# A change to a kernel

A Trainium2 kernel in raw Bass. Each change is traced through the code before it is run; then its result is given, and at the end why.

## The inputs

From the reference program:

~~~python
D_MODEL = 1024
BATCH = 1
SEQ = 256
DEPTH = 2
GRID_W = 64
CTX_LEN = 256
CHUNK = 128
Q_BLOCK = 128
ROPE_THETA = 10000.0
EPS = 1e-6
A_GROUPS = 4
A_GROUP_DIM = 128
A_WIDTH = A_GROUPS * A_GROUP_DIM
B_HEADS = 4
B_KV_HEADS = 2
B_HEAD_DIM = 128
B_Q_WIDTH = B_HEADS * B_HEAD_DIM
B_KV_WIDTH = B_KV_HEADS * B_HEAD_DIM
AB_IN_WIDTH = 2 * A_WIDTH + B_Q_WIDTH + 2 * B_KV_WIDTH
AB_OUT_WIDTH = A_WIDTH + B_Q_WIDTH
C_HEADS = 8
C_Q_RANK = 384
C_KV_RANK = 256
C_NOPE = 128
C_ROPE = 64
C_V = 128
D_FF = 2816
N_EXPERTS = 8
TOP_K = 2
D_FF_EXPERT = 3584
kernel_name = 'hybrid_gmlp_gqa_mla_moe_diffusion_trunk'
_drawn_inputs = setup_inputs
def setup_inputs(seed: int = 0) -> dict:
    key = jax.random.key(seed)
    keys = iter(jax.random.split(key, 40))
    f32 = jnp.float32
    def normal(shape, scale):
        return jax.random.normal(next(keys), shape, f32) * scale
    def gain(shape):
        return 1.0 + normal(shape, 0.02)
    ne = (DEPTH + 1) // 2
    no = DEPTH // 2
    return {
        'x': normal((BATCH, SEQ, D_MODEL), 1.0),
        'c': normal((BATCH, D_MODEL), 1.0),
        'ctx': normal((BATCH, CTX_LEN, D_MODEL), 1.0),
        'c_ctx': normal((D_MODEL,), 1.0),
        'ada_w': normal((DEPTH, D_MODEL, 6 * D_MODEL), 0.5 * D_MODEL ** -0.5),
        'ada_b': normal((DEPTH, 6 * D_MODEL), 0.02),
        'g_pre_mix': gain((DEPTH, D_MODEL)),
        'g_post_mix': gain((DEPTH, D_MODEL)),
        'g_pre_ffn': gain((DEPTH, D_MODEL)),
        'g_post_ffn': gain((DEPTH, D_MODEL)),
        'ab_w_in': normal((ne, D_MODEL, AB_IN_WIDTH), D_MODEL ** -0.5),
        'a_norm_g': gain((ne, A_WIDTH)),
        'a_ws': normal((ne, A_GROUPS, CHUNK, CHUNK), CHUNK ** -0.5),
        'a_bs': normal((ne, A_GROUPS, CHUNK), 0.02),
        'b_qnorm_g': gain((ne, B_HEAD_DIM)),
        'b_knorm_g': gain((ne, B_HEAD_DIM)),
        'ab_w_out': normal((ne, AB_OUT_WIDTH, D_MODEL), AB_OUT_WIDTH ** -0.5),
        'ffn_w_in': normal((ne, D_MODEL, 2 * D_FF), D_MODEL ** -0.5),
        'ffn_w_out': normal((ne, D_FF, D_MODEL), D_FF ** -0.5),
        'mla_w_dq': normal((no, D_MODEL, C_Q_RANK), D_MODEL ** -0.5),
        'mla_qnorm_g': gain((no, C_Q_RANK)),
        'mla_w_uq': normal((no, C_Q_RANK, C_HEADS * (C_NOPE + C_ROPE)), C_Q_RANK ** -0.5),
        'mla_w_dkv': normal((no, D_MODEL, C_KV_RANK + C_ROPE), D_MODEL ** -0.5),
        'mla_kvnorm_g': gain((no, C_KV_RANK)),
        'mla_w_ukv': normal((no, C_KV_RANK, C_HEADS * (C_NOPE + C_V)), C_KV_RANK ** -0.5),
        'mla_w_o': normal((no, C_HEADS * C_V, D_MODEL), (C_HEADS * C_V) ** -0.5),
        'moe_router': normal((no, D_MODEL, N_EXPERTS), D_MODEL ** -0.5),
        'moe_w_in': normal((no, N_EXPERTS, D_MODEL, 2 * D_FF_EXPERT), D_MODEL ** -0.5),
        'moe_w_out': normal((no, N_EXPERTS, D_FF_EXPERT, D_MODEL), D_FF_EXPERT ** -0.5),
    }
def setup_inputs(seed=0):
    import zlib
    import numpy as np
    out = dict(_drawn_inputs(seed))
    spreads = {}
    factors = {'g_pre_mix': 2.855,
     'g_post_mix': 2.866,
     'g_post_ffn': 5.996,
     'a_norm_g': 3.491,
     'a_bs': 3.044,
     'b_qnorm_g': 8.0,
     'b_knorm_g': 7.067,
     'mla_qnorm_g': 6.852,
     'mla_kvnorm_g': 3.679}
    for name, (base, spread) in spreads.items():
        noise = np.random.default_rng([zlib.crc32(name.encode()), seed]).standard_normal(out[name].shape)
        drawn = base * np.exp(spread * noise) if base else spread * noise
        out[name] = jnp.asarray(drawn.astype(out[name].dtype))
    for name, factor in factors.items():
        out[name] = (out[name] * factor).astype(out[name].dtype)
    return out
~~~

## The kernel

This version passes the check below. Parts that the changes do not touch are left out, as marked.

~~~python
from contextlib import ExitStack
import numpy as np
import concourse.bass as bass
from concourse import mybir
ALU = mybir.AluOpType
ACT = mybir.ActivationFunctionType
AXX = mybir.AxisListType.X
F32 = mybir.dt.float32
F32R = mybir.dt.float32r
BF16 = mybir.dt.bfloat16
I32 = mybir.dt.int32
U32 = mybir.dt.uint32
P = 128
D = 1024
KD = D // P
# ... lines 16 to 18 left out
NB = NTOK // P
LB = SEQ // P
GRID_W = 64
EPS = 1e-6
HD = 128
CROPE = 64
CQ, CKV = 384, 256
D_FF = 2816
NE = 8
D_FFE = 3584
UNIT = 2048
RAW = 6
SPL = 3
FCH = 512
NCH = D_FFE // FCH
# ... lines 34 to 46 stand in the diff
C_EPS, C_I8 = 1280, 1281
C_D8 = 1289
C_N = 1298
def constants():
# ... lines 51 to 55 left out
    row, col = (tok // GRID_W).astype(np.float32), (tok % GRID_W).astype(np.float32)
    for width, c0, s0 in ((HD, C_CB, C_SB), (CROPE, C_CC, C_SC)):
# ... lines 58 to 70 left out
def trunk(nc, x, c, ctx, c_ctx, ada_w, ada_b, g_pre_mix, g_post_mix, g_pre_ffn, g_post_ffn,
# ... lines 72 to 75 left out
    with es:
        def sb(name, shape, dt=F32):
            return es.enter_context(nc.sbuf_tensor(name, shape, dt))
        def sem(name):
            return es.enter_context(nc.semaphore(name))
        raw = [sb(f"raw{i}", [P, UNIT]) for i in range(RAW)]
        high = [sb(f"high{i}", [P, UNIT], F32R) for i in range(SPL)]
        low = [sb(f"low{i}", [P, UNIT], F32R) for i in range(SPL)]
# ... lines 84 to 87 left out
        K = sb("K", [P, C_N])
        mixc = sb("mixc", [P, 1280])
        vec = sb("vec", [P, 192])
        modall = sb("modall", [P, 96, 2])
        gcol = sb("gcol", [P, 32])
# ... lines 93 to 100 stand in the diff
        gg_dram = nc.dram_tensor("gg_scratch", [6, D], F32).ap()
        ident = K[:, C_ID:C_ID + P]
        xn = work[:, 0:LB * D].rearrange("p (b d) -> p b d", b=LB)
        raw_loaded = [sem(f"raw_loaded{i}") for i in range(RAW)]
# ... lines 105 to 126 stand in the diff
        def pool_low(pool, n, it=0, width=UNIT):
            split_low(pool, n, it, 0, width // 2)
        def unit_ready(pe, n, it=0):
            m = makers(n)
            pe.wait_ge(low_made[n % SPL], m * (n // SPL + 1) + it * (2 * m))
        def halves(n, a, width=UNIT):
            return [t[n % SPL][:, 0:width].rearrange("p (a n) -> p a n", a=a) for t in (high, low)]
        def product(pe, o, sh, sl, mh, ml, start, stop):
            pe.matmul(o, sh, mh, start=start, stop=False)
            pe.matmul(o, sh, ml, start=False, stop=False)
            return pe.matmul(o, sl, mh, start=False, stop=stop)
        ahk = ah[:, :].rearrange("p (k t) -> p k t", k=KD)
        alk = al[:, :].rearrange("p (k t) -> p k t", k=KD)
        modv = modall[:, :, :].rearrange("p (l a k) s -> p l a k s", l=2, a=6)
        modc = modv.rearrange("p l (w t) k s -> p l w t k s", w=2)
        rows = [work[:, 8192:8704], mixc[:, 0:512]]
# ... lines 143 to 148 left out
        HID = work[:, 0:22 * 512].rearrange("p (f t) -> p f t", f=22)
# ... lines 150 to 176 left out
        sgf = tmp[:, :].rearrange("p (a n) -> p a n", a=2)
# ... lines 178 to 182 left out
        xgh, xgl = (t[:, 0:1024].rearrange("p (k t) -> p k t", k=KD) for t in (ah, al))
        hth, htl = (t[:, 1024:2048].rearrange("p (a t) -> p a t", a=2) for t in (ah, al))
# ... lines 185 to 191 stand in the diff
                g_done u_done silu_made hid_made fd_high fd_ready
                c_copied c_turned c_scaled c_high c_ready kr_ready kr_turned kr_copied
# ... lines 194 to 198 left out
            s[name] = sem(name)
        PRE = [(NB, 0, 0), (NB, 0, 1), (NB, 1, 0), (LB, 1, 1)]
        pre = [{n: sem(f"pre{i}_{n}") for n in "diag turned scaled act_scaled high low pool_low".split()} for i in range(4)]
# ... lines 202 to 205 left out
        att = [{n: sem(f"att{i}_{n}") for n in "scored bias exp p turned pt o high low".split()} for i in range(2)]
# ... lines 207 to 216 left out
        def pre_act(act, i):
            nb, layer, place = PRE[i]
# ... lines 219 to 230 left out
        def pre_act_chunks(act, i):
            nb, layer, place = PRE[i]
# ... lines 233 to 249 left out
        def low_ready(eng, i, k):
            eng.wait_ge(pre[i]["pool_low" if k % 2 else "low"], k // 2 + 1)
# ... lines 252 to 260 left out
        def pre_dve(dve, i, link):
            nb, layer, place = PRE[i]
# ... lines 263 to 270 left out
        def pre_dve_chunks(dve, i):
            nb, layer, place = PRE[i]
# ... lines 273 to 419 left out
        def att_dve(dve, a, link, between=None):
            m = att[a]
            n = ATT[a]["n"]
            def peak(i):
# ... lines 424 to 426 left out
                dve.tensor_scalar(sc[:, NBI + i:NBI + i + 1], sc[:, MX + i:MX + i + 1], -ATT[a]["scale"], None,
                                  ALU.mult).then_inc(m["bias"], 1)
            def norm(i):
# ... lines 430 to 433 left out
                dve.tensor_scalar(p, p, sc[:, REC + i:REC + i + 1], None, ALU.mult).then_inc(m["p"], 1)
            def lower(h):
                dve.wait_ge(m["high"], h + 1)
                dve.tensor_tensor(att_out(a, h, (alk, ocl)), PS[:, 4 + h % 2, 0:256],
                                  att_out(a, h, (ahk, och)).bitcast(F32), ALU.subtract).then_inc(m["low"], 1)
            for i in range(n + 3):
# ... lines 440 to 442 left out
                    norm(i - 1)
                if i >= 3 and (i - 3) % 2 == 1:
# ... lines 445 to 469 stand in the diff
        fin, fout = rows_of(ffn_w_in[0]), rows_of(ffn_w_out[0])
        wdq, wdkv, wuq, wukv, wo = (rows_of(w[0]) for w in (mla_w_dq, mla_w_dkv, mla_w_uq, mla_w_ukv, mla_w_o))
        MLA_W = [4 * CQ] * 2 + [4 * (CKV + CROPE)] * 2 + [1536] * 3 + [2048] * 2 + [2048] * 4
# ... lines 473 to 482 left out
        NV = NE
# ... lines 484 to 490 left out
        def _(sp):
            sp.dma_start(K[:, :], consts).then_inc(s["consts_loaded"], 16)
            pk, pb = tmp[:, 0:P], tmp[:, P:2 * P]
            for r, n, src in ((0, 8, c[0].rearrange("(k p) -> k p", p=P)), (8, 8, c_ctx.rearrange("(k p) -> k p", p=P)),
# ... lines 495 to 497 left out
                              (51, 2, mla_kvnorm_g[0].rearrange("(k p) -> k p", p=P)), (53, 4, a_bs[0]),
                              (57, 16, g_post_mix.rearrange("l (k p) -> (l k) p", p=P)),
# ... lines 500 to 533 stand in the diff
                load_unit(sp, N_MLA + j, mla_src(j))
            def visit(v, e):
                wi, wo_ = rows_of(moe_w_in[0, e]), rows_of(moe_w_out[0, e])
                def up(n, it, col):
# ... lines 538 to 550 left out
            sp.wait_ge(s["route_ready"], 1)
            with sp.Fori(0, NLATE) as j:
                some, e = late_expert(sp, j)
# ... lines 554 to 562 stand in the diff
                sp.dma_start(out[0, b * P:(b + 1) * P, :], X[:, b, :]).then_inc(s["out_stored"], 16)
            sp.wait_ge(s["out_stored"], 16 * LB)
        @block.gpsimd
        def _(pool):
# ... lines 567 to 587 stand in the diff
            for n in range(N_MLA + 2, N_MOE):
                unit(n)
# ... lines 590 to 595 left out
            first = next(n for n in range(N_MOE, N_MOE + 3) if n % SPL == SPL - 1)
# ... lines 597 to 601 left out
            with pool.Fori(0, NLATE) as j:
# ... lines 603 to 607 left out
                with pool.Else():
                    pool.wait_ge(low_made[SPL - 1], 2 * (first // SPL) + (j + NV) * (4 * NCH))
                    pool.sem_inc(low_made[SPL - 1], 2 * NCH)
            res_pool(pool, 3)
        @block.scalar
        def _(act):
            for b, src in enumerate((x[0], ctx[0])):
                act.dma_start(X[:, 2 * b:2 * b + 2, :], src.rearrange("(b p) d -> p b d", p=P)).then_inc(s["x_loaded"], 16)
            act.dma_start(anb, a_norm_g[0].partition_broadcast(P)).then_inc(s["mixc_loaded"], 16)
            act.dma_start(qgb, b_qnorm_g[0].partition_broadcast(P)).then_inc(s["mixc_loaded"], 16)
            act.dma_start(kgb, b_knorm_g[0].partition_broadcast(P)).then_inc(s["mixc_loaded"], 16)
# ... lines 619 to 637 stand in the diff
                act.wait_ge(unit_used, end)
                for b in range(NB):
                    src = PS[:, (ch % 2) * 4 + b, :]
                    if ch < 2:
                        act.activation((U, V)[ch][:, b, :], src, ACT.Gelu_apprx_tanh).then_inc(s["gelu_made"], 1)
                    else:
                        act.activation((Q, KV)[ch - 2][:, b, :], src, ACT.Copy).then_inc(s[("q_copied", "kv_copied")[ch - 2]], 1)
            def gates_out(i, n, bank):
                act.wait_ge(s["gate_turned"], i + 1)
                act.activation(grow[0:8 * n, :], PS[0:8 * n, bank, 0:P], ACT.Copy).then_inc(s["gate_rows"], 1)
                act.wait_ge(s["gate_rows"], i + 1)
                act.dma_start(gg_dram[4 * i:4 * i + n].rearrange("g (k p) -> (g k) p", p=P), grow[0:8 * n, :]).then_inc(s["gg_stored"], 16)
            def qk_move(h):
                act.wait_ge(s["qk_turned"], h + 1)
                act.activation(qT[:, h, :] if h < 4 else kT[:, h - 4, :], PS[:, 6 + h % 2, :], ACT.Copy).then_inc(s["qk_ready"], 1)
# ... lines 653 to 657 left out
            for g in range(4):
                act.wait_ge(s["cat_turned"], g + 1)
                act.activation(ahk[:, g, :], PS[:, 2 + g, :], ACT.Copy).then_inc(s["cat_high"], 1)
# ... lines 661 to 666 left out
            split_high(act, N_ABOUT + 3)
            for n in range(N_FIN, N_FIN + 2):
                split_high(act, n)
            res_act(act, 0, ps_rows, (unit_used, N_ABOUT + 4))
# ... lines 671 to 699 stand in the diff
                act.activation(fh[:, f % 4, :], HID[:, f, :], ACT.Copy).then_inc(s["fd_high"], 1)
            for f in range(4):
                hidden_high(f)
            split_high(act, N_FOUT + 2)
            for d in range(10):
                act.wait_ge(unit_used, N_FOUT + d + 1)
# ... lines 706 to 717 left out
            act.wait_ge(unit_used, N_MLA + 2)
# ... lines 719 to 729 left out
            for k in range(5):
                act.wait_ge(s["c_scaled"], k + 1)
                dst = cqh[:, k, :] if k < 3 else ckh[:, k - 3, :]
# ... lines 733 to 746 left out
            for j in range(16):
                act.wait_ge(*((s["kv_done"], j + 1) if j < 15 else (unit_used, N_MLA + 9)))
                dst = knT[:, j, :] if j < 8 else V1[:, (j - 8) // 2, ((j - 8) % 2) * 512:((j - 8) % 2 + 1) * 512]
# ... lines 750 to 808 left out
            with act.Fori(0, NLATE) as j:
# ... lines 810 to 817 left out
                with act.Else():
                    act.wait_ge(high_made, N_MOE + v * VISIT)
                    act.sem_inc(high_made, VISIT)
# ... lines 821 to 825 left out
        def _(dve):
            class Link:
                n = 0
                def __call__(self, ins):
                    ins.then_inc(s["dve_step"], 1)
# ... lines 831 to 843 stand in the diff
                link(dve.tensor_tensor(v, v, bias, ALU.add))
            def gain_scale(l, w):
                g = vec[:, 16 + 16 * w + 8 * l:24 + 16 * w + 8 * l].unsqueeze(2).broadcast_to([P, KD, 2])
                return dve.scalar_tensor_tensor(out=scol[:, l, w, :, :], in0=modc[:, l, w, 1, :, :], scalar=1.0,
                                                in1=g, op0=ALU.add, op1=ALU.mult)
            def gates(l, streams):
                for w in range(2):
                    for st in range(streams):
# ... lines 852 to 871 stand in the diff
                v = t.rearrange("p (h a s f) -> p h a s f", a=2, s=2, f=f)
# ... lines 873 to 882 left out
            def mean_squares(v, groups):
                for h0 in range(0, groups, 8):
                    sq = tmp[:, :].rearrange("p (g d) -> p g d", g=8)
# ... lines 886 to 900 stand in the diff
            dve.wait_ge(s["gelu_made"], 8)
# ... lines 902 to 908 stand in the diff
            dve.tensor_tensor(V, V, anb.unsqueeze(1).broadcast_to([P, NB, 512]), ALU.mult).then_inc(s["vn_ready"], 1)
# ... lines 910 to 940 left out
            dve.tensor_scalar(sc[:, 96:104], sc[:, 96:104], 1.0 / P, EPS, ALU.mult, ALU.add).then_inc(s["gn_ms"], 1)
# ... lines 942 to 957 left out
            for n in range(N_FIN, N_FIN + 2):
                vector_low(dve, n)
            res_dve(dve, 0, ps_rows, lambda b: GG[:, b // LB, :], link)
# ... lines 961 to 996 stand in the diff
            link(gain_scale(1, 0))
            gain_scale(1, 1).then_inc(s["cols_ready"], 1)
# ... lines 999 to 1061 left out
            LOG, BEST, IDX, OH, SUMS, LATE = 0, 16, 192, 208, 34, 36
# ... lines 1063 to 1078 left out
            first, second = (rs[:, OH + 16 * t:OH + 16 * t + 16].rearrange("p (b e) -> p b e", b=LB) for t in range(2))
# ... lines 1080 to 1187 left out
            with dve.Fori(0, NLATE) as j:
# ... lines 1189 to 1193 left out
                with dve.Else():
                    for sl in range(SPL):
                        m = makers(sl)
                        before = m * len([n for n in range(N_MOE) if n % SPL == sl])
                        dve.wait_ge(low_made[sl], before + v * (2 * NCH * m))
                        dve.sem_inc(low_made[sl], 2 * NCH)
# ... lines 1200 to 1206 left out
        def _(pe):
            pe.wait_ge(s["consts_loaded"], 16)
            pe.wait_ge(s["pack_loaded"], 16 * 10)
# ... lines 1210 to 1252 stand in the diff
                    wh, wl = halves(u, 4)
# ... lines 1254 to 1261 stand in the diff
                                low_ready(pe, 0, kk)
# ... lines 1263 to 1269 stand in the diff
                if b >= 2:
                    pe.wait_ge(s["gated"], b - 1)
# ... lines 1272 to 1288 left out
            pe.transpose(PS[0:32, 0, 0:P], gcol[:, 0:32], ident).then_inc(s["gate_turned"], 1)
# ... lines 1290 to 1298 left out
            pe.wait_ge(att[0]["low"], 8)
            pe.wait_ge(s["cat_low"], 4)
            for j in range(4):
                u = N_ABOUT + j
                unit_ready(pe, u)
                wh, wl = halves(u, 2)
                for b in range(NB):
                    for k in range(2):
                        kk = 2 * j + k
                        for hf in range(2):
                            last = product(pe, PS[:, 2 * b + hf, :], ahk[:, kk, b * P:(b + 1) * P], alk[:, kk, b * P:(b + 1) * P],
                                           wh[:, k, hf * 512:(hf + 1) * 512], wl[:, k, hf * 512:(hf + 1) * 512],
                                           kk == 0, kk == KD - 1)
                    if j == 3 and b < NB - 1:
# ... lines 1313 to 1343 stand in the diff
                unit_ready(pe, u)
                wh, wl = halves(u, 2)
# ... lines 1346 to 1355 left out
                last.then_inc(unit_used, 1)
            pre_pe(pe, 2)
            pe.wait_ge(s["gate_cols"], 2)
            pe.transpose(PS[0:16, 3, 0:P], gcol[:, 0:16], ident).then_inc(s["gate_turned"], 1)
            for j in range(4):
# ... lines 1361 to 1364 left out
                wh, wl = halves(u, 4, MLA_W[j])
# ... lines 1366 to 1386 left out
            for b in range(LB):
                for k in range(3):
                    wh, wl = (t[:, :, HD:HD + CROPE] for t in uq[k])
                    last = product(pe, PS[:, b, :], cqh[:, k, b * P:(b + 1) * P], cql[:, k, b * P:(b + 1) * P], wh, wl, k == 0, k == 2)
                last.then_inc(s["qr_done"], 1)
            for h in range(8):
                if h >= 4:
                    pe.wait_ge(s["qn_moved"], h - 3)
                for k in range(3):
                    wh, wl = (t[:, h, 0:HD] for t in uq[k])
# ... lines 1397 to 1418 left out
            for j in range(16):
                if j >= 6:
                    pe.wait_ge(s["kv_moved"], j - 5)
                for k in range(2):
                    if j < 8:
                        wh, wl = (t[:, j, 0:HD] for t in ukv[k])
                        last = product(pe, PS[:, j % 6, :], wh, wl, ckh[:, k, :], ckl[:, k, :], k == 0, k == 1)
                    else:
                        b, hf = (j - 8) // 2, (j - 8) % 2
                        wh, wl = (t[:, 4 * hf:4 * hf + 4, HD:2 * HD] for t in ukv[k])
# ... lines 1429 to 1436 left out
            for j in range(4):
                u = N_MLA + 9 + j
                unit_ready(pe, u)
                wh, wl = halves(u, 2)
# ... lines 1441 to 1475 left out
            def up(n, it, par, parts=(0, 1)):
                for gu in parts:
                    for kh in range(2):
                        u = n + 2 * gu + kh
                        unit_ready(pe, u, it)
                        wh, wl = halves(u, 4)
# ... lines 1482 to 1579 left out
~~~

## The check

Each version is built for the chip and then run in the instruction-level simulator with its race detector on. The run must end, and the outputs must be finite and agree with the reference within bounds. A version can fail by a data race, a semaphore race, a deadlock, NaN or inf, wrong values, a read of memory that it has not written, or a refusal by the build. The simulator fills memory that was never written with NaN and refuses most reads of bytes that still belong to an earlier tile.

## Change 1, to the kernel above

~~~diff
--- before.py
+++ after.py
@@ -34,13 +34,20 @@
 TOP = 2
 NLATE = TOP * SEQ // (P + 1)
 VISIT = NCH * 6
-N_ABIN = [8, 18, 28, 30]
-N_ADA = [0, 10, 20]
-N_ABOUT = 32
-N_FIN = 36
-N_FOUT = 82
+N_ABIN = [0, 2, 4, 6]
+N_ABOUT = 8
+N_FIN = 12
+N_FOUT = N_FIN + 22
 N_MLA = N_FOUT + 11
 N_MOE = N_MLA + 13
+N_ADA = 48
+ADA_AFTER = [2, 2, 2, 2] + [1] * 16 + [0, 0]
+ORDER = "a" * 6 + "m" + "a" * 6 + "m" + "aaaam" * 2 + "aaaa" + "m" * 8
+ORDER += "".join("mm" + "a" * (ADA_AFTER[2 * j] + ADA_AFTER[2 * j + 1]) for j in range(11)) + "m" * 24
+ADA_DONE = [f for f in range(20) if sum(ADA_AFTER[:f + 1]) % 8 == 0]
+RAW_M = [u for u, kind in enumerate(ORDER) if kind == "m"]
+RAW_A = [u for u, kind in enumerate(ORDER) if kind == "a"]
+assert len(RAW_M) == N_MOE and len(RAW_A) == N_ADA
 C_ID, C_TRI, C_IOTA = 0, 128, 256
 C_CB, C_SB = 512, 768
 C_CC, C_SC = 1024, 1152
@@ -93,8 +100,7 @@
         grow = sb("grow", [32, P])
         scol = sb("scol", [P, 2, 2, KD, 2])
         sc = sb("sc", [P, 160])
-        sil = sb("sil", [P, 2, KD])
-        act4 = sb("act4", [P, KD, 4], F32R)
+        act2 = sb("act2", [P, KD, 32])
         late = sb("late", [P, 2, NE], I32)
         work = sb("work", [P, 11 * 1024])
         PS = es.enter_context(nc.psum_tensor("PS", [P, 8, 512], F32))
@@ -105,22 +111,39 @@
         high_made = sem("high_made")
         low_made = [sem(f"low_made{i}") for i in range(SPL)]
         unit_used = sem("unit_used")
+        ada_used = sem("ada_used")
+        def slot(n):
+            return RAW_M[n] if n < N_MOE else n + N_ADA
+        def raw_free(sp, u, it=0):
+            if u < RAW:
+                return
+            if u - RAW < len(ORDER) and ORDER[u - RAW] == "a":
+                sp.wait_ge(ada_used, RAW_A.index(u - RAW) + 1)
+            else:
+                n = RAW_M.index(u - RAW) if u - RAW < len(ORDER) else u - RAW - N_ADA
+                m = makers(n)
+                sp.wait_ge(low_made[n % SPL], m * (n // SPL + 1) + it * (2 * m))
         def load_unit(sp, n, src, it=0):
-            if n >= RAW:
-                m = makers(n)
-                sp.wait_ge(low_made[n % SPL], m * ((n - RAW) // SPL + 1) + it * (2 * m))
-            dst = raw[n % RAW][:, 0:src.shape[1] * src.shape[2]].rearrange("p (a n) -> p a n", a=src.shape[1])
-            sp.dma_start(dst, src).then_inc(raw_loaded[n % RAW], 16)
+            u = slot(n)
+            raw_free(sp, u, it)
+            dst = raw[u % RAW][:, 0:src.shape[1] * src.shape[2]].rearrange("p (a n) -> p a n", a=src.shape[1])
+            sp.dma_start(dst, src).then_inc(raw_loaded[u % RAW], 16)
+        def load_ada(sp, a):
+            u = RAW_A[a]
+            layer, g, k = a // 24, a // 8 % 3, a % 8
+            raw_free(sp, u)
+            sp.dma_start(raw[u % RAW][:, :], ada_w[layer, k * P:(k + 1) * P, g * UNIT:(g + 1) * UNIT]).then_inc(raw_loaded[u % RAW], 16)
         def split_high(act, n, it=0, width=UNIT):
-            act.wait_ge(raw_loaded[n % RAW], 16 * (n // RAW + 1) + it * 16)
+            u = slot(n)
+            act.wait_ge(raw_loaded[u % RAW], 16 * (u // RAW + 1) + it * 16)
             if n >= SPL:
                 act.wait_ge(unit_used, n - SPL + 1 + it * 6)
-            act.activation(high[n % SPL][:, 0:width], raw[n % RAW][:, 0:width], ACT.Copy).then_inc(high_made, 1)
+            act.activation(high[n % SPL][:, 0:width], raw[u % RAW][:, 0:width], ACT.Copy).then_inc(high_made, 1)
         def makers(n):
             return 2 if n % SPL == SPL - 1 else 1
         def split_low(eng, n, it, c0, c1):
             eng.wait_ge(high_made, n + 1 + it * 6)
-            eng.tensor_tensor(low[n % SPL][:, c0:c1], raw[n % RAW][:, c0:c1],
+            eng.tensor_tensor(low[n % SPL][:, c0:c1], raw[slot(n) % RAW][:, c0:c1],
                               high[n % SPL][:, c0:c1].bitcast(F32), ALU.subtract).then_inc(low_made[n % SPL], 1)
         def vector_low(dve, n, it=0, width=UNIT):
             split_low(dve, n, it, 0 if makers(n) == 1 else width // 2, width)
@@ -185,7 +208,7 @@
         s = {}
         for name in """consts_loaded pack_loaded x_loaded mixc_loaded gg_loaded gg_stored
                 rt_loaded rt_high rt_ready lt_copied logits_turned out_stored
-                pack_turned vec_ready silu_ready act_high act_ready rows_copied cols_turned cols_taken cols_ready
+                pack_turned vec_ready silu_ready act_zeroed act_ready rows_copied cols_turned cols_taken cols_ready
                 gate_cols gate_turned gate_rows ws_turned ws_ready dve_step
                 gelu_made q_copied kv_copied gn_ms gn_root vn_ready mix_done gated cat_turned
                 cat_high cat_low qk_turned qk_ready qn_ready kn_ready
@@ -445,25 +468,16 @@
                     lower((i - 3) // 2)
                 if between and i in BETWEEN:
                     between(BETWEEN.index(i))
-        def ada_low(dve, g, it, n, buf, bank, first=False):
-            for q in range(4):
-                js = [(0, 1), (2, 3), (4, 5), ()][q]
-                for j in js:
-                    vector_low(dve, n + j + 3, it)
-                dve.wait_ge(unit_used, n + 2 * q + 2 + it * 6)
-                if q == 0 and not first:
-                    dve.wait_ge(s["cols_turned"], g)
-                dve.tensor_copy(rows[buf][32 * q:32 * q + 4, :], PS[0:4, bank + q, :]).then_inc(s["rows_copied"], 1)
-            if not first:
-                for j in (6, 7):
-                    vector_low(dve, n + j + 3, it)
+        def rows_copy(dve, g, bank):
+            dve.wait_ge(ada_used, 8 * (g + 1))
+            if g:
+                dve.wait_ge(s["cols_turned"], g)
+            dve.tensor_copy(rows[g // 3], PS[:, bank, :]).then_inc(s["rows_copied"], 1)
         def cols_take(dve, g, bank):
             dve.wait_ge(s["cols_turned"], g + 1)
             t = PS[:, bank, :].rearrange("p (k q r) -> p q k r", k=4, q=4)
-            dst = modall[:, bass.ds(g * 16, 16), :].rearrange("p (q k) s -> p q k s", q=4)
+            dst = modall[:, g * 16:(g + 1) * 16, :].rearrange("p (q k) s -> p q k s", q=4)
             dve.tensor_copy(dst, t[:, :, :, 0:2]).then_inc(s["cols_taken"], 1)
-            dve.wait_ge(s["cols_taken"], g * 2 + 1)
-            dve.tensor_tensor(dst, dst, t[:, :, :, 2:4], ALU.add).then_inc(s["cols_taken"], 1)
         def rows_of(w):
             return w.rearrange("(k p) n -> p k n", p=P)
         abin, about = rows_of(ab_w_in[0]), rows_of(ab_w_out[0])
@@ -500,34 +514,32 @@
                               (73, 16, g_post_ffn.rearrange("l (k p) -> (l k) p", p=P))):
                 sp.dma_start(pk[r:r + n, :], src).then_inc(s["pack_loaded"], 16)
             sp.dma_start(pb[0:96, :], ada_b.rearrange("l (k p) -> (l k) p", p=P)).then_inc(s["pack_loaded"], 16)
-            def ada_group(layer, n, it, col):
-                w = rows_of(ada_w[layer])
-                for q in range(4):
-                    for kh in range(2):
-                        load_unit(sp, n + 2 * q + kh, w[:, 4 * kh:4 * kh + 4, bass.ds(col + q * 512, 512)], it)
-            def abin_chunk(ch):
+            def abin_unit(ch, kh):
+                load_unit(sp, N_ABIN[ch] + kh, abin[:, 4 * kh:4 * kh + 4, ch * 512:(ch + 1) * 512])
+            for a in range(6):
+                load_ada(sp, a)
+            abin_unit(0, 0)
+            for a in range(6, 12):
+                load_ada(sp, a)
+            abin_unit(0, 1)
+            for a in range(12, 16):
+                load_ada(sp, a)
+            for kh in range(2):
+                abin_unit(1, kh)
+                for a in range(4):
+                    load_ada(sp, 16 + 4 * kh + a)
+            for ch in (2, 3):
                 for kh in range(2):
-                    load_unit(sp, N_ABIN[ch] + kh, abin[:, 4 * kh:4 * kh + 4, ch * 512:(ch + 1) * 512])
-            ada_group(0, N_ADA[0], 0, 0)
-            abin_chunk(0)
-            ada_group(0, N_ADA[1], 0, 2048)
-            abin_chunk(1)
-            ada_group(0, N_ADA[2], 0, 4096)
-            abin_chunk(2)
-            abin_chunk(3)
+                    abin_unit(ch, kh)
             for j in range(4):
                 load_unit(sp, N_ABOUT + j, about[:, 2 * j:2 * j + 2, :])
-            def fin_pair(n, it, col):
-                load_unit(sp, n, fin[:, :, bass.ds(col, 256)], it)
-                load_unit(sp, n + 1, fin[:, :, bass.ds(col + D_FF, 256)], it)
-            for j in range(3):
-                fin_pair(N_FIN + 2 * j, 0, j * 256)
-            with sp.Fori(0, 3) as i:
-                fin_pair(N_FIN + 6, i * 2, i * 512 + 3 * 256)
-                ada_group(1, N_FIN + 8, i * 2, i * 2048)
-                fin_pair(N_FIN + 16, i * 2, i * 512 + 4 * 256)
-            for j in range(2):
-                fin_pair(N_FIN + 42 + 2 * j, 0, (9 + j) * 256)
+            a = 24
+            for j in range(11):
+                for gu in range(2):
+                    load_unit(sp, N_FIN + 2 * j + gu, fin[:, :, gu * D_FF + j * 256:gu * D_FF + (j + 1) * 256])
+                for _ in range(ADA_AFTER[2 * j] + ADA_AFTER[2 * j + 1]):
+                    load_ada(sp, a)
+                    a += 1
             for j in range(11):
                 load_unit(sp, N_FOUT + j, fout[:, 2 * j:2 * j + 2, :])
             for j in range(13):
@@ -554,9 +566,9 @@
                 with sp.If(some > 0):
                     visit(j + NV, e)
                 with sp.Else():
-                    for n in range(N_MOE, N_MOE + 6):
-                        r = n % RAW
-                        sp.wait_ge(raw_loaded[r], 16 * (n // RAW) + (j + NV) * (16 * NCH))
+                    for u in range(slot(N_MOE), slot(N_MOE) + 6):
+                        r = u % RAW
+                        sp.wait_ge(raw_loaded[r], 16 * (u // RAW) + (j + NV) * (16 * NCH))
                         sp.sem_inc(raw_loaded[r], 16 * NCH)
             for b in range(LB):
                 sp.wait_ge(s["resid_done" if b % 2 else "resid_pool"], 6)
@@ -567,21 +579,12 @@
             def unit(n):
                 if n % SPL == SPL - 1:
                     pool_low(pool, n, 0, MLA_W[n - N_MLA] if N_MLA <= n < N_MOE else UNIT)
-            for n in range(9):
-                unit(n)
             pre_pool(pool, 0)
-            for n in range(9, N_FIN + 2):
+            for n in range(N_FIN + 2):
                 unit(n)
             res_pool(pool, 0)
             pre_pool(pool, 1)
-            unit(N_FIN + 2)
-            for n in range(N_FIN + 3, N_FIN + 6):
-                unit(n)
-            with pool.Fori(0, 3) as i:
-                for n in range(N_FIN + 6, N_FIN + 18):
-                    if n % SPL == SPL - 1:
-                        pool_low(pool, n, i * 2)
-            for n in range(N_FIN + 42, N_MLA + 2):
+            for n in range(N_FIN + 2, N_MLA + 2):
                 unit(n)
             res_pool(pool, 1)
             pre_pool(pool, 2)
@@ -619,19 +622,18 @@
             act.dma_start(work[:, 10240:10752].rearrange("p (g i) -> p g i", g=4),
                           a_ws[0].rearrange("g i j -> i g j")).then_inc(s["mixc_loaded"], 16)
             act.wait_ge(s["pack_turned"], 1)
-            act.activation(sil[:, :, :].rearrange("p s k -> p (s k)"), PS[:, 7, 0:16], ACT.Silu).then_inc(s["silu_ready"], 1)
-            act.wait_ge(s["silu_ready"], 1)
-            act.activation(act4[:, :, 0:2], sil[:, :, :].rearrange("p s k -> p k s"), ACT.Copy).then_inc(s["act_high"], 1)
+            act.wait_ge(s["act_zeroed"], 1)
+            act.activation(act2[:, :, 0:2].rearrange("p k s -> p s k"), PS[:, 7, 0:16].rearrange("p (s k) -> p s k", s=2),
+                           ACT.Silu).then_inc(s["act_ready"], 1)
             pre_act(act, 0)
-            for n in range(11):
-                split_high(act, n)
+            split_high(act, 0)
             pre_act_chunks(act, 0)
-            ahead = 11
+            ahead = 1
             for ch in range(4):
                 end = N_ABIN[ch] + 2
-                for n in range(ahead, min(end + 3, N_ABOUT)):
+                for n in range(ahead, min(end + 2, N_ABOUT)):
                     split_high(act, n)
-                ahead = max(ahead, min(end + 3, N_ABOUT))
+                ahead = max(ahead, min(end + 2, N_ABOUT))
                 if ch >= 2:
                     act.wait_ge(s["gn_ms"], ch - 1)
                     act.activation(sc[:, 96:112], sc[:, 96:112], ACT.Sqrt).then_inc(s["gn_root"], 1)
@@ -671,29 +673,18 @@
             split_high(act, N_FIN + 2)
             pre_act(act, 1)
             pre_act_chunks(act, 1)
-            def ffn_silu(f0, n, it, i):
-                if f0 % 2 == 0:
-                    act.wait_ge(s["g_done"], f0 // 2 + 1 + i * 2)
+            def ffn_silu(f):
+                if f % 2 == 0:
+                    act.wait_ge(s["g_done"], f // 2 + 1)
                 else:
-                    act.wait_ge(unit_used, n + it * 6)
-                if f0 >= 2:
-                    act.wait_ge(s["hid_made"], f0 - 1 + i * 4)
-                act.activation(sgf[:, f0 % 2, :], PS[:, 2 * (f0 % 2), :], ACT.Silu).then_inc(s["silu_made"], 1)
-            def ffn_pair(f0, n, it, i):
-                for j in range(2):
-                    ffn_silu(f0 + j, n + j, it, i)
-                    split_high(act, n + j + 3, it)
-            for j in range(3):
-                ffn_pair(2 * j, N_FIN + 2 * j, 0, 0)
-            with act.Fori(0, 3) as i:
-                ffn_pair(6, N_FIN + 6, i * 2, i)
-                for j in range(8):
-                    split_high(act, N_FIN + 8 + j + 3, i * 2)
-                ffn_pair(8, N_FIN + 16, i * 2, i)
-            ffn_pair(18, N_FIN + 42, 0, 0)
-            ffn_silu(20, N_FIN + 44, 0, 0)
-            split_high(act, N_FOUT + 1)
-            ffn_silu(21, N_FIN + 45, 0, 0)
+                    act.wait_ge(unit_used, N_FIN + f)
+                if f >= 2:
+                    act.wait_ge(s["hid_made"], f - 1)
+                act.activation(sgf[:, f % 2, :], PS[:, 2 * (f % 2), :], ACT.Silu).then_inc(s["silu_made"], 1)
+            for f in range(21):
+                ffn_silu(f)
+                split_high(act, N_FIN + f + 3)
+            ffn_silu(21)
             act.wait_ge(unit_used, N_FOUT)
             def hidden_high(f):
                 act.wait_ge(s["hid_made"], f + 1)
@@ -831,13 +822,11 @@
                     self.n += 1
                     dve.wait_ge(s["dve_step"], self.n)
             link = Link()
+            dve.memset(act2[:, :, :], 0.0).then_inc(s["act_zeroed"], 1)
             dve.wait_ge(s["pack_turned"], 1)
-            dve.wait_ge(s["silu_ready"], 1)
+            dve.wait_ge(s["act_ready"], 1)
             dve.tensor_copy(vec[:, 0:89], PS[:, 7, 0:89])
             dve.tensor_copy(vec[:, 96:192], PS[:, 7, 96:192]).then_inc(s["vec_ready"], 1)
-            dve.wait_ge(s["act_high"], 1)
-            dve.tensor_tensor(act4[:, :, 2:4], sil[:, :, :].rearrange("p s k -> p k s"),
-                              act4[:, :, 0:2].bitcast(F32), ALU.subtract).then_inc(s["act_ready"], 1)
             def mod_ready(l, a0, a1):
                 v = modv[:, l, a0:a1].rearrange("p a k s -> p (a k) s")
                 bias = vec[:, 96 + 48 * l + 8 * a0:96 + 48 * l + 8 * a1].unsqueeze(2).broadcast_to([P, 8 * (a1 - a0), 2])
@@ -852,20 +841,18 @@
                         o = 8 * (w * streams + st)
                         last = dve.tensor_tensor(gcol[:, o:o + 8], modc[:, l, w, 2, :, st], g_post[w][:, l, :], ALU.mult)
                 last.then_inc(s["gate_cols"], 1)
-            link(dve.memset(rows[0], 0.0))
             pre_dve(dve, 0, link)
-            for n in range(3):
-                vector_low(dve, n)
-            ada_low(dve, 0, 0, N_ADA[0], 0, 4, first=True)
             dve.wait_ge(s["ws_turned"], 1)
             dve.tensor_copy(wsT, PS[:, 3, :].rearrange("p (g i) -> p g i", g=4)).then_inc(s["ws_ready"], 1)
+            vector_low(dve, 0)
+            rows_copy(dve, 0, 4)
             cols_take(dve, 0, 7)
-            dve.wait_ge(s["cols_taken"], 2)
+            dve.wait_ge(s["cols_taken"], 1)
             mod_ready(0, 0, 2)
             gain_scale(0, 0).then_inc(s["cols_ready"], 1)
             dve.wait_ge(s["cols_ready"], 1)
             pre_dve_chunks(dve, 0)
-            for n in (9, 10):
+            for n in (1, 2):
                 vector_low(dve, n)
             def rope(t, heads, width, cc, ss, scr):
                 f = width // 4
@@ -886,15 +873,14 @@
                     link(dve.tensor_tensor(sq, v[:, h0:h0 + 8, :], v[:, h0:h0 + 8, :], ALU.mult))
                     link(dve.tensor_reduce(sc[:, 96 + h0:104 + h0], sq, AXX, ALU.add))
                 dve.tensor_scalar(sc[:, 96:96 + groups], sc[:, 96:96 + groups], 1.0 / P, EPS, ALU.mult, ALU.add).then_inc(s["gn_ms"], 1)
-            for n in range(11, 13):
+            rows_copy(dve, 1, 7)
+            cols_take(dve, 1, 6)
+            for n in range(3, 6):
                 vector_low(dve, n)
-            ada_low(dve, 1, 0, N_ADA[1], 0, 4)
-            cols_take(dve, 1, 7)
-            for n in range(21, 23):
-                vector_low(dve, n)
-            ada_low(dve, 2, 0, N_ADA[2], 0, 0)
-            cols_take(dve, 2, 3)
-            dve.wait_ge(s["cols_taken"], 6)
+            rows_copy(dve, 2, 3)
+            cols_take(dve, 2, 2)
+            vector_low(dve, 6)
+            dve.wait_ge(s["cols_taken"], 3)
             mod_ready(0, 2, 6)
             gates(0, 2)
             gain_scale(0, 1).then_inc(s["cols_ready"], 1)
@@ -902,7 +888,7 @@
             dve.wait_ge(s["mixc_loaded"], 64)
             vg = V.rearrange("p b (g d) -> p (b g) d", d=P)
             mean_squares(vg, 16)
-            vector_low(dve, 31)
+            vector_low(dve, 7)
             dve.wait_ge(s["gn_root"], 1)
             link(dve.reciprocal(sc[:, 112:128], sc[:, 96:112]))
             link(dve.tensor_tensor(vg, vg, sc[:, 112:128].unsqueeze(2).broadcast_to([P, 16, P]), ALU.mult))
@@ -961,36 +947,28 @@
             pre_dve(dve, 1, link)
             pre_dve_chunks(dve, 1)
             vector_low(dve, N_FIN + 2)
-            def ffn_hidden(f0, f, n, it, i):
-                dve.wait_ge(s["silu_made"], f0 + 1 + i * 4)
-                if f0 % 2 == 0:
-                    dve.wait_ge(s["u_done"], f0 // 2 + 1 + i * 2)
+            def ffn_hidden(f):
+                dve.wait_ge(s["silu_made"], f + 1)
+                if f % 2 == 0:
+                    dve.wait_ge(s["u_done"], f // 2 + 1)
                 else:
-                    dve.wait_ge(unit_used, n + 1 + it * 6)
-                dve.tensor_tensor(HID[:, bass.ds(f, 1), :].rearrange("p a t -> p (a t)"), sgf[:, f0 % 2, :],
-                                  PS[:, 2 * (f0 % 2) + 1, :], ALU.mult).then_inc(s["hid_made"], 1)
-            def ffn_pair(f0, f, n, it, i):
-                for j in range(2):
-                    ffn_hidden(f0 + j, f + j, n + j, it, i)
-                    vector_low(dve, n + j + 3, it)
-            for j in range(3):
-                ffn_pair(2 * j, 2 * j, N_FIN + 2 * j, 0, 0)
-            with dve.Fori(0, 3) as i:
-                ffn_pair(6, i * 4 + 6, N_FIN + 6, i * 2, i)
-                ada_low(dve, i + 3, i * 2, N_FIN + 8, 1, 4)
-                ffn_pair(8, i * 4 + 8, N_FIN + 16, i * 2, i)
-                cols_take(dve, i + 3, 7)
-            ffn_pair(18, 18, N_FIN + 42, 0, 0)
-            ffn_hidden(20, 20, N_FIN + 44, 0, 0)
-            vector_low(dve, N_FOUT + 1)
-            ffn_hidden(21, 21, N_FIN + 45, 0, 0)
+                    dve.wait_ge(unit_used, N_FIN + f + 1)
+                dve.tensor_tensor(HID[:, f, :], sgf[:, f % 2, :], PS[:, 2 * (f % 2) + 1, :], ALU.mult).then_inc(s["hid_made"], 1)
+            for f in range(22):
+                ffn_hidden(f)
+                if f < 21:
+                    vector_low(dve, N_FIN + f + 3)
+                if f in ADA_DONE:
+                    rows_copy(dve, 3 + ADA_DONE.index(f), 4)
+                if f - 1 in ADA_DONE:
+                    cols_take(dve, 3 + ADA_DONE.index(f - 1), 7)
             def hidden_low(f):
                 dve.wait_ge(s["fd_high"], f + 1)
                 dve.tensor_tensor(fl[:, f % 4, :], HID[:, f, :], fh[:, f % 4, :].bitcast(F32), ALU.subtract).then_inc(s["fd_ready"], 1)
             for f in range(4):
                 hidden_low(f)
             vector_low(dve, N_FOUT + 2)
-            dve.wait_ge(s["cols_taken"], 12)
+            dve.wait_ge(s["cols_taken"], 6)
             mod_ready(1, 0, 6)
             dve.wait_ge(s["gate_rows"], 1)
             gates(1, 1)
@@ -1210,43 +1188,32 @@
             pe.transpose(PS[:, 7, 0:89], tmp[0:89, 0:P], K[0:89, C_ID:C_ID + 89])
             pe.transpose(PS[:, 7, 96:192], tmp[0:96, P:2 * P], K[0:96, C_ID:C_ID + 96]).then_inc(s["pack_turned"], 1)
             pe.wait_ge(s["act_ready"], 1)
-            def ada(n, it, g, bank, first=False):
+            def ada(a, bank):
+                g, k, u = a // 8, a % 8, RAW_A[a]
+                if k == 0 and g:
+                    pe.wait_ge(s["rows_copied"], g)
+                pe.wait_ge(raw_loaded[u % RAW], 16 * (u // RAW + 1))
                 for q in range(4):
-                    if not first:
-                        pe.wait_ge(s["rows_copied"], (g - 1) * 4 + (q + 1))
-                        if q == 3:
-                            pe.wait_ge(s["cols_taken"], g * 2)
-                    for kh in range(2):
-                        u = n + 2 * q + kh
-                        unit_ready(pe, u, it)
-                        wh, wl = halves(u, 4)
-                        for k in range(4):
-                            a = act4[:, 4 * kh + k, :]
-                            pe.matmul(PS[0:4, bank + q, :], a, wh[:, k, :], start=(kh == 0 and k == 0), stop=False)
-                            last = pe.matmul(PS[0:4, bank + q, :], a, wl[:, k, :], start=False, stop=(kh == 1 and k == 3))
-                        last.then_inc(unit_used, 1)
-            def ada_turn(g, buf, bank):
-                pe.wait_ge(s["rows_copied"], g * 4 + 4)
+                    last = pe.matmul(PS[32 * q:32 * q + 32, bank, :], act2[:, k, :], raw[u % RAW][:, q * 512:(q + 1) * 512],
+                                     start=(k == 0), stop=(k == 7))
+                last.then_inc(ada_used, 1)
+            def ada_turn(g, bank):
+                pe.wait_ge(s["rows_copied"], g + 1)
                 for k in range(4):
-                    last = pe.transpose(PS[:, bank, k * P:(k + 1) * P], rows[buf][:, k * P:(k + 1) * P], ident)
+                    last = pe.transpose(PS[:, bank, k * P:(k + 1) * P], rows[g // 3][:, k * P:(k + 1) * P], ident)
                 last.then_inc(s["cols_turned"], 1)
             pe.wait_ge(s["vec_ready"], 1)
-            ada(N_ADA[0], 0, 0, 4, first=True)
             pe.wait_ge(s["mixc_loaded"], 64)
             for g in range(4):
                 last = pe.transpose(PS[:, 3, g * P:(g + 1) * P], work[:, 10240 + g * P:10240 + (g + 1) * P], ident)
             last.then_inc(s["ws_turned"], 1)
-            ada_turn(0, 0, 7)
+            for a in range(8):
+                ada(a, 4)
+            ada_turn(0, 7)
             pe.wait_ge(s["ws_ready"], 1)
-            pe.wait_ge(s["cols_taken"], 2)
+            pe.wait_ge(s["cols_taken"], 1)
             pre_pe(pe, 0)
             for ch in range(4):
-                if ch in (1, 2):
-                    bank = 4 * (ch % 2)
-                    if ch == 2:
-                        pe.wait_ge(s["gelu_made"], NB)
-                    ada(N_ADA[ch], 0, ch, bank)
-                    ada_turn(ch, 0, bank + 3)
                 for kh in range(2):
                     u = N_ABIN[ch] + kh
                     unit_ready(pe, u)
@@ -1254,8 +1221,8 @@
                     for b in range(NB):
                         if kh == 0 and ch >= 2:
                             pe.wait_ge(s["gelu_made"], (ch - 2) * NB + b + 1)
-                        if kh == 0 and ch in (1, 2) and b == 3:
-                            pe.wait_ge(s["cols_taken"], 2 * (ch + 1))
+                        if kh == 0 and ch in (1, 2) and b == 2:
+                            pe.wait_ge(s["cols_taken"], ch + 1)
                         for k in range(4):
                             kk = 4 * kh + k
                             if ch == 0 and b == 0:
@@ -1263,7 +1230,20 @@
                             last = product(pe, PS[:, (ch % 2) * 4 + b, :], ahk[:, kk, b * P:(b + 1) * P],
                                            alk[:, kk, b * P:(b + 1) * P], wh[:, k, :], wl[:, k, :],
                                            kk == 0, kk == KD - 1)
-                    last.then_inc(unit_used, 1)
+                        if b == NB - 1:
+                            last.then_inc(unit_used, 1)
+                        if ch == 0:
+                            if (kh, b) == (0, 0):
+                                pe.wait_ge(pre[0]["act_scaled"], KD)
+                            ada(8 + 4 * kh + b, 7)
+                        if ch == 1 and (kh, b) == (0, 1):
+                            pe.wait_ge(s["gelu_made"], NB)
+                        if ch == 1 and (kh, b) != (0, 0):
+                            ada(16 + 4 * kh + b - (kh == 0), 3)
+                        if ch == 1 and (kh, b) == (0, 3):
+                            ada(19, 3)
+                        if ch in (1, 2) and (kh, b) == (0, 0):
+                            ada_turn(ch, 6 if ch == 1 else 2)
             pe.wait_ge(s["vn_ready"], 1)
             pe.wait_ge(s["q_copied"], NB)
             for b in range(NB):
@@ -1313,31 +1293,28 @@
                         last.then_inc(s["y_done"], 1)
                 last.then_inc(unit_used, 1)
             pre_pe(pe, 1)
-            def ffn_pair(f0, n, it, i):
-                for j in range(2):
-                    f = f0 + j
-                    for gu in range(2):
-                        if j == 0:
-                            unit_ready(pe, n + gu, it)
-                        if gu == 0 and f >= 2:
-                            pe.wait_ge(s["hid_made"], f - 1 + i * 4)
-                        wh, wl = (t[:, :, j * P:(j + 1) * P] for t in halves(n + gu, KD))
-                        for k in range(KD):
-                            if f == gu == 0:
-                                low_ready(pe, 1, k)
-                            last = product(pe, PS[:, 2 * (f % 2) + gu, :], wh[:, k, :], wl[:, k, :], ahk[:, k, :], alk[:, k, :],
-                                           k == 0, k == KD - 1)
-                        last.then_inc(s[("g_done", "u_done")[gu]] if j == 0 else unit_used, 1)
-            for j in range(3):
-                ffn_pair(2 * j, N_FIN + 2 * j, 0, 0)
-            with pe.Fori(0, 3) as i:
-                ffn_pair(6, N_FIN + 6, i * 2, i)
-                ada(N_FIN + 8, i * 2, i + 3, 4)
-                ffn_pair(8, N_FIN + 16, i * 2, i)
-                ada_turn(i + 3, 1, 7)
-            for j in range(2):
-                ffn_pair(18 + 2 * j, N_FIN + 42 + 2 * j, 0, 0)
-            pe.wait_ge(s["cols_taken"], 12)
+            a = 24
+            for f in range(22):
+                j = f % 2
+                for gu in range(2):
+                    n = N_FIN + f - j + gu
+                    if j == 0:
+                        unit_ready(pe, n)
+                    if gu == 0 and f >= 2:
+                        pe.wait_ge(s["hid_made"], f - 1)
+                    wh, wl = (t[:, :, j * P:(j + 1) * P] for t in halves(n, KD))
+                    for k in range(KD):
+                        if f == gu == 0:
+                            low_ready(pe, 1, k)
+                        last = product(pe, PS[:, 2 * (f % 2) + gu, :], wh[:, k, :], wl[:, k, :], ahk[:, k, :], alk[:, k, :],
+                                       k == 0, k == KD - 1)
+                    last.then_inc(s[("g_done", "u_done")[gu]] if j == 0 else unit_used, 1)
+                for _ in range(ADA_AFTER[f]):
+                    ada(a, 4)
+                    a += 1
+                if f - 1 in ADA_DONE:
+                    ada_turn(3 + ADA_DONE.index(f - 1), 7)
+            pe.wait_ge(s["cols_taken"], 6)
             pe.wait_ge(s["hid_made"], 22)
             for d in range(11):
                 u = N_FOUT + d
~~~

### Trace

1. Hunks in order.
 - Constants: N_ABIN, N_ABOUT, N_FIN, N_FOUT renumbered, and ADA units removed from the split numbering; ORDER, RAW_M and RAW_A map raw slots.
 - SBUF: `sil` and `act4` go; `act2` [P,8,32] fp32 comes.
 - Helpers: `ada_used`, `slot`, `raw_free`, `load_ada`; `split_high` and `split_low` use `slot(n) % RAW`.
 - Semaphore names: `act_high` goes, `act_zeroed` comes.
 - DVE helpers: `rows_copy` and a one-step `cols_take`.
 - SP: load order rewritten, Else loop over `slot(N_MOE)`.
 - Pool: unit ranges. ACT: Silu into `act2`, split order, static FFN. DVE: memset, low order, static FFN.
 - PE: `ada` writes four quadrants of one bank (4, 7, 3, then 4); turns use banks 7, 6, 2, then 7.

2. Numbering. N_FIN=12, N_FOUT=34, N_MLA=45, N_MOE=58. ORDER starts with 24 a's and 12 m's, then 22 m's with sum(ADA_AFTER)=8+16=24 a's, then 24 m's: 58 m, 48 a, 106 slots. Both assertions hold. Modulo 3, old and new agree: N_ABOUT 32/8 give 2, N_FIN 36/12 give 0, N_FOUT 82/34 give 1, N_MLA 93/45 give 0, N_MOE 106/58 give 1. So `makers` falls on the same tail units as before.

3. Does SP's issue order match ORDER? Slots 0-5 are a0-5, 6 m0, 7-12 a6-11, 13 m1, 14-17 a12-15, 18 m2, 19-22 a16-19, 23 m3, 24-27 a20-23, 28-35 m4-11. SP issues a0-5, abin 0, a6-11, abin 1, a12-15, unit 2, a16-19, unit 3, a20-23, then 4..11. FFN follows "mm"+4 twice, then "mm"+2. They match.

4. Raw reuse. Loading m0 (slot 6) waits `ada_used` 1. a11 (slot 12) waits low_made for m0. m2 (slot 18) waits a11; m3 (23) waits a15; m4 (28) waits a19. For MoE, slot(58)=106 and 106-6=100 lies in ORDER's all-m tail, so it maps to m52, with `it*(2*m)` unchanged. Residues are 4,5,0,1,2,3, and the Else count `16 * (u // RAW)` equals the earlier loads of that slot. A slot gets its next DMA only after the last reader, so no `raw_loaded` wait can be met by two loads.

5. Start-up cycle? ACT `split_high(act, 0)` needs m0, hence a0 used. PE runs `ada(0..7,4)` after `act_ready`, `vec_ready` and `ws_turned`'s own transposes, none of which needs a split. DVE does `vector_low(dve, 0)`, then `rows_copy(dve, 0, 4)` at ada_used 8; `ada_turn(0, 7)` waits rows_copied 1; cols_taken 1 frees PE. No cycle.

6. ch0 on PE: units 0 and 1, with ada(8..11) and ada(12..15) into bank 7. ACT splits 1, 2, 3 before gelu: 2 needs a11 (PE at kh0,b3), 3 needs unit_used 1 and a15. DVE lows 1 and 2 precede rows_copy(1) at ada_used 16. Unit 1 needs only low_made[1], which precedes the slower low 2. Progress follows.

7. ch1: b0 writes bank 4; `ada_turn(1, 6)` waits rows_copied 2, so bank 7 has been read. b2 (bank 6) waits cols_taken 2. `ada` indices: (0,1..3) give 16,17,18, then 19, then 20..23. Bank 3 is written after gelu_made 4. DVE lows 3, 4, 5: high 4 needs m4, freed by a19; high 5 needs unit_used 3 and m5, freed by low 3, issued just before. ch2: b0 uses bank 0, `ada_turn(2, 2)` waits rows_copied 3, b2 waits cols_taken 3. Low 6 follows cols_take(2). Low 7 follows mean_squares; ACT's gn_ms wait follows split 7, whose unit_used 5 comes from ch2 kh0. This closes.

8. Is bank 7 free of pre-block 0's reads when ada(8) writes it? The removed placement wrote banks 4-7 after all eight low_ready waits; the new one comes after four, plus `pe.wait_ge(pre[0]["act_scaled"], KD)`. Which banks `pre_pe` turns into, and whether `act_scaled` covers every PSUM reader or counts to 8, stands in left-out lines. The explicit wait is aimed at that reader; nothing printed contradicts it. It stays the open point. In FFN, ada(24) comes after f=0, whose low_ready ran through k=7, a stronger order.

9. Arithmetic. `act2[:, k, :]` is 32 columns, 30 of them zero by the memset; `act_zeroed` orders memset before Silu, and `act_ready` orders Silu before PE. Output PS[32q:32q+32] starts at 0/32/64/96, and 512 fp32 is one bank. The Trainium skill's PSUM page says a first matmul clears bits for the bank × written quadrants only, so four `start=(k == 0)` do not disturb each other. All 128 rows are written before rows_copy, so no NaN comes from the dropped memset of `rows[0]`. The transpose gives column 32q+r, and `(k q r)` with r=32 takes 0:2. Modall index g*16+4q+k matches col g*2048+512q+128k. Operands are both plain F32, so the old high/low add has nothing to sum. Silu's input (s k) maps to act2's (k,s) correctly.

10. Bank 7 at FFN. `ADA_DONE` cumulates 2,4,6,8 (f=3), 16 (f=11), 24 (f=19): [3,11,19]. `ada_turn(4, 7)` at f=12 waits rows_copied 5 but not cols_taken 4. Can it overtake cols_take(3)? That read is earlier on the DVE queue (f=4) than rows_copy(4) at f=11; the skill states VectorE is strict FIFO, and the next op starts after the pipe empties. Ordered. Bank 4 is guarded by `pe.wait_ge(s["rows_copied"], g)`; mixc rows by `cols_turned`, g.

11. FFN deadlock, f=3 to 5. DVE: hidden 3, low 18, rows_copy(3) at ada_used 32. High 18 needs unit_used 16 (PE f=3) and slot 52, freed by a30 (slot 46), which PE runs after f=3. PE f=4 then waits rows_copied 4 at a32, met. DVE low 19 needs unit 16 used, at f=5, which needs hid_made 4: met at f=3. At f=19, a46 and a47 follow, and the turn falls at f=20. `cols_taken` 6 is waited by PE before FOUT and by DVE before `mod_ready(1, 0, 6)`. Silu's `N_FIN + f` for f=1 is 13, unit 12's gate half; hidden waits 14. Correct.

12. Aliases. HID f=16 is work[8192:8704], which is rows[0]; rows[0] serves only g<3, finished in ch2. Group 2's turn precedes unit_used 6, which ACT awaits before Q copies. Space grows by 1024 minus 192 bytes; the total cannot be formed.

13. Weighing. No certain fault was found. The riskiest new access is ada(8) into bank 7, closed on print by the `act_scaled` wait only as far as unseen lines agree; a data race there is the chief alternative. Forecast: the version is expected to pass.

Verdict before the run: it passes the check (chance of passing: 74 in 100).

### Result

The version passed the check. It also gave the right result on a Trainium2 chip.

## Why change 1 passed

A near version failed with a semaphore race:

~~~text
SemaphoreRace: SP (I-688) increments semaphore 104:raw_loaded4 from 1280 to 1392 and is not ordered after Activation (I-2136)'s wait for it >= 1280, which can be met by SP (I-631) (incremented it to 1280) and also by this update: on hardware the wait may pass after either.
~~~

From that version to this one:

~~~diff
--- before.py
+++ after.py
@@ -567,7 +567,7 @@
                     visit(j + NV, e)
                 with sp.Else():
-                    for n in range(N_MOE, N_MOE + 6):
-                        r = n % RAW
-                        sp.wait_ge(raw_loaded[r], 16 * (n // RAW) + (j + NV) * (16 * NCH))
+                    for u in range(slot(N_MOE), slot(N_MOE) + 6):
+                        r = u % RAW
+                        sp.wait_ge(raw_loaded[r], 16 * (u // RAW) + (j + NV) * (16 * NCH))
                         sp.sem_inc(raw_loaded[r], 16 * NCH)
             for b in range(LB):
~~~

The place that could most easily have broken is the skipped visit in SP's `Else`. `sp.sem_inc(raw_loaded[r], 16 * NCH)` stands in for seven loads, so it may run only when every earlier load of that buffer has landed. The change splits the numbering: `N_MOE` falls to 58, while raw buffers go by slot, and `slot(N_MOE)` is 106.

The residue is 4 under both numbers, so the near version touches the right semaphore. The quotient differs: `58 // 6` is 9, `106 // 6` is 17. Buffer 4 has 17 loads before the expert part, 272 counts, and each visit adds 112. At visit index 9 the count due is 272 + 1008 = 1280. The near version waits for 144 + 1008 = 1152, which is below even the 1168 that held before visit index 8. So the `sem_inc` to 1392 is ordered neither behind the load that makes 1280 nor behind ACT's wait in `split_high` for 1280, and that wait could be met by either. That is the message's pair.

`sp.wait_ge(raw_loaded[r], 16 * (u // RAW) + (j + NV) * (16 * NCH))` with `u` from `slot(N_MOE)` waits for exactly 1280. The rule comes from the message; the counts come from the code.

The trace in hindsight. The forecast was right. Step 4 decided it: it took residues and the `Else` count from slot 106, though it argued only about loads, not the `sem_inc`.

Step 11 is false in "At f=19, a46 and a47 follow": through f=18 the sum is 23, so a46 runs at f=18 and a47 alone at f=19.

Step 10 is false in "the next op starts after the pipe empties": the skill's VectorE page says an instruction that is not held starts earlier. The checker accepted the order.

Step 8 rested on left-out lines, the banks of `pre_pe` and the reach of `act_scaled`; the result settles that doubt for this run. Step 12 could not total the space, and the build accepted it.

To carry over. When a change splits one numbering into two, recompute in every skipped-branch `wait_ge` and `sem_inc` the exact count of earlier increments, quotient as well as residue, because an equal residue can hide a wait that is too low.
